# A change to a kernel

A Trainium2 kernel in raw Bass. Each change is traced through the code before it is run; then its result is given, and at the end why.

## The inputs

From the reference program:

~~~python
D_MODEL = 1024
BATCH = 1
SEQ = 512
DEPTH = 2
DEC_BATCH = 1
DEC_SEQ = 512
PAST_LEN = 128
N_META = 16
N_MIXERS = 2
N_ATTN_LAYERS = (DEPTH + 1) // 2
N_SSD_LAYERS = DEPTH // 2
EPS = 1e-6
MLA_HEADS = 16
QK_NOPE_DIM = 64
QK_ROPE_DIM = 32
QK_HEAD_DIM = QK_NOPE_DIM + QK_ROPE_DIM
V_HEAD_DIM = 64
Q_LORA_RANK = 384
KV_LORA_RANK = 256
ROPE_BASE = 10000.0
Q_BLOCK = 128
D_INNER = 2 * D_MODEL
SSD_HEAD_DIM = 64
SSD_HEADS = D_INNER // SSD_HEAD_DIM
SSD_GROUPS = 4
HEADS_PER_GROUP = SSD_HEADS // SSD_GROUPS
D_STATE = 128
D_CONV = 5
CONV_DIM = D_INNER + 2 * SSD_GROUPS * D_STATE
CHUNK = 128
META_PAD = CHUNK - N_META
FFN_HIDDEN = -(-8 * D_MODEL // (3 * 256)) * 256
kernel_name = 'hybrid_mla_ssd_encoder'
~~~

The reference program's inputs, by name, type and shape:

~~~text
x_prompt: float32 [1, 512, 1024]
x_sample: float32 [1, 512, 1024]
meta_tokens: float32 [16, 1024]
mix_norm: float32 [2, 1024]
ffn_norm: float32 [2, 1024]
mla_w_in: float32 [1, 1024, 672]
mla_q_norm: float32 [1, 384]
mla_kv_norm: float32 [1, 256]
mla_w_q_up: float32 [1, 384, 1536]
mla_w_kv_up: float32 [1, 256, 2048]
mla_q_head_norm: float32 [1, 96]
mla_k_head_norm: float32 [1, 96]
mla_w_out: float32 [1, 1024, 1024]
ssd_w_in: float32 [1, 1024, 5184]
ssd_conv_w: float32 [1, 5, 3072]
ssd_conv_b: float32 [1, 3072]
ssd_dt_bias: float32 [1, 2, 32]
ssd_a_log: float32 [1, 2, 32]
ssd_d: float32 [1, 32]
ssd_norm: float32 [1, 2048]
ssd_w_out: float32 [1, 2048, 1024]
ffn_w_gate: float32 [2, 1024, 2816]
ffn_w_up: float32 [2, 1024, 2816]
ffn_w_down: float32 [2, 2816, 1024]
final_norm: float32 [1024]
~~~

## The kernel

This version passes the check below. Parts that the changes do not touch are left out, as marked.

~~~python
import math
from contextlib import ExitStack, contextmanager
import numpy as np
import concourse.bass as bass
from concourse import mybir
F32 = mybir.dt.float32
F32R = mybir.dt.float32r
I32 = mybir.dt.int32
ALU = mybir.AluOpType
ACT = mybir.ActivationFunctionType
AX_X = mybir.AxisListType.X
AX_XY = mybir.AxisListType.XY
# ... lines 13 to 17 left out
L = N_META + SEQ
T = NSEQ * L
# ... lines 20 to 25 left out
KD = D_MODEL // P
EPS = 1e-6
HEADS, NOPE, ROPE, VD = 16, 64, 32, 64
QK = NOPE + ROPE
PAIRS = HEADS // 2
Q_RANK, KV_RANK = 384, 256
KQ, KKV = Q_RANK // P, KV_RANK // P
# ... lines 33 to 40 left out
F_STEPS = F_TILES // F_STEP
# ... lines 42 to 46 left out
HALF = 4
GC = HPG * SP_
SCAN = GROUPS * WIN
JOBS = 7
READS = 7
# ... lines 52 to 57 stand in the diff
FACTOR_BANKS = (2, 5)
SOON = 4
TURN_BANKS = (4, 6, 7, 4)
LAST_TURN_BANKS = (0, 1, 3, 4)
CW = 106
KB = 5
KW = NSEQ * KB
QHALF = L // 2
PER_HEAD = NSEQ * KB
A_SCORE, A_TURN, A_OUT, A_PREP, A_STAT = 0, 2, 4, 5, 7
TURN_DVE = 3
RING = 4
# ... lines 70 to 72 left out
U_MLA_IN = KQ + KKV + 1
# ... lines 74 to 80 left out
U0_OUT = U0_PAIR + PAIRS * U_PAIR
# ... lines 82 to 94 left out
KH = KD // 2
PRODUCT_PAIRS = 2 * (F_STEPS - 1)
# ... lines 97 to 101 left out
LAST_PAIR = PRODUCT_PAIRS - 1
def product_order():
    order = []
    for p in range(LAST_PAIR):
# ... lines 106 to 109 left out
    p = LAST_PAIR
# ... lines 111 to 116 left out
UP_TAKEN = {0: 1, 3: 2, 1: 3, 2: 4}
LAST_UP_TAKEN = {3: 1, 0: 2, 1: 3, 2: 4}
PRODUCTS = 7 * PRODUCT_PAIRS
DOWN_ORDER = (1, 5, 6, 3, 7, 2, 4)
DOWN_GROUPS = (F_STEPS - 1) // 2
# ... lines 122 to 127 stand in the diff
    return (base, base + 4) if p % 2 == 0 else (base + 3, base + 5)
def step_down(u0, i):
    return u0 + PLAIN + 6 * i + 1 if i < F_STEPS - 1 else u0 + PLAIN + 6 * i
# ... lines 131 to 137 stand in the diff
    def __init__(self, k, u0, v0):
        self.first, self.u0, self.v0, self.down = k == 0, u0, v0, v0 + PLAIN - 2
        self.w = L if self.first else SEQ
        self.n = NSEQ * self.w
        self.gain = ("ffn0", "ffn1")[k]
        self.parts = 2 if self.first else 1
        self.products = product_order()
        if not self.first:
            self.products += [(PRODUCT_PAIRS + sp, k) for sp in range(DOWN_PAIRS) for k in DOWN_ORDER]
        self.at = {x: t for t, x in enumerate(self.products)}
        self.ready = {5: 1, 7: 2, 6: 3, 4: 4} if self.first else {6: 1, 5: 2, 7: 3, 4: 4}
    def taken(self, p, q):
        if self.first or p % 2 == 0:
            return 4 * p + (LAST_TAKEN if p == LAST_PAIR else TAKEN)[q]
        return 4 * p + (LAST_UP_TAKEN if p == LAST_PAIR else UP_TAKEN)[q]
    def cut(self, ap):
        return ap.rearrange("p (h n) -> p h n", h=self.parts)
# ... lines 155 to 164 left out
for _name, _w in (("mix0", KD), ("ffn0", KD), ("mix1", KD), ("ffn1", KD), ("final", KD),
                  ("q_norm", KQ), ("kv_norm", KKV), ("q_head", 2), ("k_nope", 1), ("k_rope", 1),
# ... lines 167 to 180 left out
class Counts:
# ... lines 182 to 189 left out
    def want(self, sem, k=1):
        self.seen[sem.name] = self.seen.get(sem.name, 0) + k
        return self._value(0, sem)
    def ahead(self, sem, k=1):
        return self._value(0, sem) + k
    def adds(self, sem, k=1):
        self.made[sem.name] = self.made.get(sem.name, 0) + k
        return k
    def given(self, sem):
        assert self.made.get(sem.name, 0) > 0
# ... lines 200 to 223 left out
def prep_orders():
# ... lines 225 to 228 left out
    for j in range(HEADS - 1):
# ... lines 230 to 237 left out
            prep += [("v", nxt // 4, i) for i in range(len(V_PARTS))]
        if nxt % 2 and nxt + 1 < HEADS:
            prep += [("k", (nxt + 1) // 2, s) for s in both]
            stats.append(("k", (nxt + 1) // 2))
# ... lines 242 to 247 stand in the diff
def window_start(w):
    return w // CPS * L + N_META + w % CPS * CK if w < WIN else (w - WIN) * L
def real(ap):
    return seqs(ap)[:, :, N_META:]
def encoder(nc, tensors):
# ... lines 253 to 263 left out
    opd_d = nc.dram_tensor("opd", (OPERANDS, DOWN_GROUPS, P, F_STEP * SEQ), F32, kind="Internal").ap()
    keys_d = nc.dram_tensor("keyf", (PAIRS, 2 * KW, CW), F32, kind="Internal").ap()
# ... lines 266 to 269 left out
    H = sb("H", [P, KD, T])
# ... lines 271 to 280 left out
    MX, SSUM, SINV = (sb(n, [CW, RING]) for n in ("MX", "SSUM", "SINV"))
# ... lines 282 to 300 left out
    with ExitStack() as s:
        Chi, Clo = sb("Chi", [P, KQ + KKV, T], F32R, s), sb("Clo", [P, KQ + KKV, T], F32R, s)
# ... lines 303 to 306 left out
        with ExitStack() as s2:
            QR = sb("QR", [P, T], F32, s2)
            PR = [sb(f"PR{k}", [CW, L], F32, s2) for k in range(2)]
# ... lines 310 to 313 left out
    with ExitStack() as s:
        Ohi, Olo = sb("Ohi", [P, KD, T], F32R, s), sb("Olo", [P, KD, T], F32R, s)
    with ExitStack() as s:
# ... lines 317 to 323 left out
        with ExitStack() as s2:
            TFS.append([sb(f"TF{k}r", [P, 2, KH, SEQ], F32, s2) for k in range(1, 4)])
            SUMS = [[sb(n, [P, KH * P], F32, s2) for n in ("S1r", "S4r", "O6")]]
# ... lines 327 to 383 left out
        f.sg, f.hq = ([f.quarter(t, q) for q in range(4)] for t in ((GATE, SILU), (HID, SQ)))
# ... lines 385 to 445 left out
    PS = base.enter_context(nc.psum_tensor("PS", [P, 8, 512], F32))
# ... lines 447 to 479 left out
    hi_ready, u_ready = sem("hi_ready"), sem("u_ready")
# ... lines 481 to 484 left out
    prep_full, prep_taken, stats_full, stats_taken = (sem(n) for n in ("prep_full", "prep_taken", "stats_full", "stats_taken"))
# ... lines 486 to 489 left out
    sc_full, nb_ready, p_full, pt_full = (sem(n) for n in ("sc_full", "nb_ready", "p_full", "pt_full"))
    pt_vector, pt_scalar, rinv_ready = sem("pt_vector"), sem("pt_scalar"), sem("rinv_ready")
    ov_full, o_evicted, w_high = sem("ov_full"), sem("o_evicted"), sem("w_high")
    o_split = sem("o_split")
# ... lines 494 to 522 left out
    def _(sp):
# ... lines 524 to 629 left out
        def save_quadrant(f, p, q):
            sp.wait_ge(f.quad_taken.sem, f.quad_taken.at(f.taken(p, q)))
            tiles = hid_d[F_STEP * (p // 2 + 1):F_STEP * (p // 2 + 2)]
            sp.dma_start(f.quarter(tiles, q), f.hq[q]).then_inc(f.quad_out[q].sem, 16)
        def load_down(f, n):
# ... lines 635 to 638 left out
            for k in range(2):
                if n < 2:
                    sp.wait_ge(f.low_made.sem, f.low_made.at(f.at[LAST_PAIR, ((5, 2), (7, 4))[n][k]] + 1))
# ... lines 642 to 644 left out
        def load_factor_quarter(f, p, q):
            g, h = divmod(p - PRODUCT_PAIRS, 2)
# ... lines 647 to 650 left out
        def save_operand(f, p, k):
            i, at = p // 2, f.hq[{1: 0, 5: 1, 7: 2, 3: 3, 4: 1}.get(k, 0)]
            if k in (1, 2, 3):
                sp.wait_ge(f.quad_taken.sem, f.quad_taken.at(f.taken(p, {1: 0, 2: 2, 3: 3}[k])))
            else:
                sp.wait_ge(f.sum_taken.sem, f.sum_taken.at(4 * i + {5: 1, 7: 2, 6: 3, 4: 4}[k]))
            out = {1: f.quad_out[0], 5: f.quad_out[1], 4: f.quad_out[1], 7: f.quad_out[2], 3: f.quad_out[3],
                   6: f.t2_out, 2: f.b21_out}[k]
            sp.dma_start(opd_d[DOWN_ORDER.index(k), i // F_STEP][:, i % F_STEP * SEQ:(i % F_STEP + 1) * SEQ],
                         f.sg[2] if k == 2 else SUMS[1][2][:] if k == 6 else at).then_inc(out.sem, 16)
        def load_operand(f, g, o):
            k, steps = DOWN_ORDER[o], F_STEP * (g + 1)
            if g > 1:
                sp.wait_ge(f.prod_done.sem, f.prod_done.at(f.at[PRODUCT_PAIRS + 2 * g - 3, k] + 1))
            elif g or k == 4:
                sp.wait_ge(f.prod_done.sem, f.prod_done.at(PRODUCTS))
            else:
                sp.wait_ge(f.prod_done.sem, f.prod_done.at(f.at[LAST_PAIR, (6, 5, 7)[o // 2]] + 1))
# ... lines 669 to 673 left out
        def load_last_group(f):
            for k in range(F_STEP):
                sp.wait_ge(f.prod_done.sem, f.prod_done.at(f.at[PRODUCT_PAIRS + DOWN_PAIRS - 3, DOWN_ORDER[k]] + 1))
                sp.dma_start(f.plain_hidden[1][:, k, :].bitcast(F32), f.tile(hid_d[k])).then_inc(f.hid_in[k].sem, 16)
        def load_factors_down(f):
            for p in range(LAST_PAIR, PRODUCT_PAIRS + DOWN_PAIRS):
                g, h = divmod(p - PRODUCT_PAIRS, 2)
                for i, (k, q) in enumerate(((6, 0), (7, 2), (2, 1), (4, 3))):
                    sp.wait_ge(f.low_made.sem, f.low_made.at(f.at[p, k] + 1))
                    if p == LAST_PAIR and i == 0:
                        sp.wait_ge(f.sum_made.sem, f.sum_made.at(4 * PRODUCT_PAIRS))
                    if p + 1 < PRODUCT_PAIRS + DOWN_PAIRS:
                        load_factor_quarter(f, p + 1, q)
                    elif i in (2, 3):
                        load(step_down(f.u0, 0) + i - 2, (f.down + i) % 2)
# ... lines 689 to 694 stand in the diff
                if p == LAST_PAIR:
                    for o in range(OPERANDS - 1):
# ... lines 697 to 703 stand in the diff
        def load_hidden(f, g):
            if g == 0:
                sp.wait_ge(f.plain_out.sem, f.plain_out.at(16 * F_STEP))
                sp.wait_ge(f.prod_done.sem, f.prod_done.at(f.at[LAST_PAIR, 6] + 1))
            elif g == 1:
                sp.wait_ge(f.prod_done.sem, f.prod_done.at(len(f.products)))
            elif g < GROUPS_DOWN - 1:
# ... lines 711 to 716 left out
        def load_feed(f):
# ... lines 718 to 722 left out
            for p in range(PRODUCT_PAIRS if f.first else LAST_PAIR):
                more = p < LAST_PAIR
# ... lines 725 to 728 left out
                elif more:
# ... lines 730 to 740 left out
                if p and p % 2 == 0:
                    if f.first:
                        save_quadrant(f, p - 1, 1)
                    else:
                        save_operand(f, p - 1, 5)
                        save_operand(f, p - 1, 7)
# ... lines 747 to 749 left out
                if not f.first:
                    for k in (1, 3) if p % 2 else (6, 2, 4) if p else ():
                        save_operand(f, p - 1 + p % 2, k)
                elif p % 2:
# ... lines 754 to 762 left out
            save_quadrant(f, LAST_PAIR, 2)
            save_quadrant(f, LAST_PAIR, 1)
# ... lines 765 to 770 left out
        sp.wait_ge(qs_ready, HEADS)
# ... lines 772 to 810 left out
        for k in range(KD):
            sp.wait_ge(out_ready, k + 1)
            sp.dma_start(real_half(out_d[k], 1), real_half(H[:, k, :], 1)).then_inc(out_done, 16)
        sp.wait_ge(out_done, 16 * NSEQ * KD)
    @block.gpsimd
    def _(pool):
        c = Counts()
        def split(s, loads=1):
# ... lines 819 to 823 left out
            pool.tensor_tensor(Wlo[s][:], Wraw[s][:], Whi[s][:].bitcast(F32), ALU.subtract)\
# ... lines 825 to 843 left out
        pool.tensor_tensor(Whi[s][:, 0:2 * KKV], Wraw[s][:, 0:2 * KKV],
                           ones.unsqueeze(1).broadcast_to([P, 2 * KKV, P]), ALU.mult)\
            .then_inc(pool_steps, c.adds(pool_steps))
        pool.wait_ge(pool_steps, c.given(pool_steps))
        pool.tensor_tensor(Wlo[s][:, 0:2 * KKV], Wraw[s][:, 0:2 * KKV], Whi[s][:, 0:2 * KKV].bitcast(F32),
                           ALU.subtract).then_inc(w_full[s], c.adds(w_full[s]))
        for j in range(HEADS):
# ... lines 851 to 854 left out
        def low_factor(f, j):
            p, k = f.products[j]
            pool.wait_ge(f.high_made.sem, f.high_made.at(j + 1))
            pool.tensor_tensor(f.oplo[j % SLOTS], FIRST_S2 if (p, k) == (0, 6) else f.factors[k],
                               f.ophi[j % SLOTS].bitcast(F32), ALU.subtract).then_inc(f.low_made.sem, 1)
        def factor_sums(f, p):
# ... lines 861 to 865 left out
            pool.tensor_tensor(r21, r11, r21, ALU.subtract).then_inc(f.sum_made.sem, 1)
            pool.wait_ge(f.sum_made.sem, f.sum_made.at(4 * p + 2))
            pool.tensor_tensor(r11 if p else FIRST_S2, f.s1, r11, ALU.subtract).then_inc(f.sum_made.sem, 1)
        def fourth_sum(f, p):
# ... lines 870 to 872 left out
            pool.tensor_tensor(f.s4, f.raw[1], f.raw[0] if p else FIRST_S2, ALU.subtract).then_inc(f.sum_made.sem, 1)
        def split_feed(f):
            factor_sums(f, 0)
            fourth_sum(f, 0)
            for j, (p, k) in enumerate(f.products):
                if k == 6 and 0 < p < PRODUCT_PAIRS:
                    factor_sums(f, p)
                if 0 < p < PRODUCT_PAIRS and k == (5 if p == LAST_PAIR else 6):
                    fourth_sum(f, p)
                low_factor(f, j)
                if k == 1 and p >= PRODUCT_PAIRS:
                    factor_sums(f, p)
                    fourth_sum(f, p)
            for n in range(F_TILES if f.first else F_STEP):
# ... lines 887 to 892 stand in the diff
        for v in range(V_Z, V_OUT):
            split(v % 2, 2)
        def low_part(n):
            s = (V_OUT + n) % 2
            pool.wait_ge(raw_full[s], c.want(raw_full[s], 16))
            pool.wait_ge(whi_ready, n + 1)
            pool.tensor_tensor(Wlo[s][:], Wraw[s][:], Whi[s][:].bitcast(F32), ALU.subtract)\
# ... lines 900 to 980 left out
    def _(pe):
        c = Counts()
        now = {"slot": None, "release": None}
        def mm(out, lhsT, rhs, start=True, stop=True):
            ins = pe.matmul(out, lhsT, rhs, start=start, stop=stop, skip_group_check=True)
            if now["release"] is not None:
                ins.then_inc(w_free[now["release"]], c.adds(w_free[now["release"]]))
                now["release"] = None
            return ins
# ... lines 990 to 1005 left out
        def real_product(out, blocks, Xhi, Xlo, kts, at, ready=None, inside=None):
# ... lines 1007 to 1059 left out
        pe.wait_ge(u_ready, c.want(u_ready, KQ + KKV))
        def wait_prep(*use):
            n = PREP[use]
            if n:
                pe.wait_ge(prep_taken, n)
# ... lines 1065 to 1082 left out
        def project_k(p, s, bank=A_PREP):
# ... lines 1084 to 1088 left out
            project(pair(bank), s, range(2 * KQ, 2 * KQ + KKV), range(KQ, KQ + KKV)).then_inc(prep_full, 1)
        def project_q(x, s, part, bank=A_PREP):
            now["slot"] = unit_qk(x // 2) % 2
            of = range(x % 2 * KQ, x % 2 * KQ + KQ)
            if part == 0:
                if x:
                    wait_prep("q", x, s)
                project(pair(bank), s, of, range(KQ), 0, 5)
                return
            project(pair(bank), s, of, range(KQ), 5).then_inc(prep_full, 1)
            if x % 2 and s:
                now["release"] = now["slot"]
        def project_v(g, part, bank=A_PREP):
# ... lines 1102 to 1106 left out
            for w in range(*V_PARTS[part]):
                i = w - V_PARTS[part][0]
                for kt in range(KKV):
                    for p, (Xs, W) in enumerate(((Chi, Whi), (Chi, Wlo), (Clo, Whi))):
                        ins = mm(PS[0:CW, bank + i // 2, i % 2 * 2 * P:(i % 2 + 1) * 2 * P],
                                 Xs[:, KQ + kt, key_start(w):key_start(w) + CW], W[s][:, kt:2 * KKV:KKV, :],
                                 start=(kt == 0 and p == 0), stop=(kt == KKV - 1 and p == 2))
# ... lines 1114 to 1116 left out
        def spread(out, s, factor):
            for w, lo, hi in pieces[s]:
                at = key_start(w) - s * L
                ins = mm(out[:, lo // QHALF, lo % QHALF:lo % QHALF + hi - lo],
# ... lines 1121 to 1144 left out
        def turn_outputs(p, s):
            pe.wait_ge(o_evicted, 2 * PER_HEAD * p + PER_HEAD + KB * (s + 1))
            wait_prep("o", p, s)
            for b in range(KB):
                ins = pe.transpose(PS[:, A_PREP + b // 4, b % 4 * CW:(b % 4 + 1) * CW], O[p % 2][:, KB * s + b, :],
                                   ident[0:CW, 0:CW])
            ins.then_inc(prep_full, 1)
# ... lines 1152 to 1165 stand in the diff
            pe.wait_ge(p_full, t + 1)
            if t:
                pe.wait_ge(pt_vector, t)
                pe.wait_ge(pt_scalar, t)
            for b in range(KB):
                ins = pe.transpose(PS[0:CW, A_TURN + b // TURN_DVE, b % TURN_DVE * CW:(b % TURN_DVE + 1) * CW],
                                   PR[t % 2][:, key_start(b):key_start(b) + CW], ident[0:CW, 0:CW])
                if b in (TURN_DVE - 1, KB - 1):
                    ins.then_inc(pt_full, 1)
        def outputs(t):
            x, n = divmod(t, PER_HEAD)
# ... lines 1177 to 1180 left out
            if t % (4 * PER_HEAD) == 0:
                pe.wait_ge(prep_taken, PREP["v", x // 4, len(V_PARTS) - 1] + 1)
# ... lines 1183 to 1195 left out
        for n in range(NB):
            ins = mm(PS[:, 4 + n, 0:NT], pair_sum, CF[0][:, n * NT:(n + 1) * NT])
# ... lines 1198 to 1201 left out
        for s in range(NSEQ):
            pe.wait_ge(prep_taken, PREP["k", 0, s] + 1)
# ... lines 1204 to 1208 left out
        pe.wait_ge(prep_taken, PREP["q", 0, 1] + 1)
# ... lines 1210 to 1220 left out
        pe.wait_ge(prep_taken, PREP["ks", 0, 0] + 1)
        project_v(0, 3)
        for j in range(HEADS):
            nxt = j + 1
            for n in range(PER_HEAD):
                t = j * PER_HEAD + n
# ... lines 1227 to 1231 left out
                if nxt < HEADS:
# ... lines 1233 to 1261 left out
        def feed_forward(f, b0):
# ... lines 1263 to 1326 left out
            def down_product(t):
# ... lines 1328 to 1332 left out
                if sp % 2 == 0:
                    pe.wait_ge(f.operand_ready.sem, f.operand_ready.at(OPERANDS * g + o + 1))
                for x in range(2):
# ... lines 1336 to 1340 left out
                    elif (k, x) == (2, 0):
                        pe.wait_ge(f.sum_taken.sem, f.sum_taken.at(4 * (LAST_PAIR // 2) + 2))
# ... lines 1343 to 1353 left out
            def last_group():
                hi, lo = f.plain_hidden
                for m in range(KD):
# ... lines 1357 to 1360 left out
                    if m == 1:
                        pe.wait_ge(f.added.sem, f.added.at(FACTOR_TIMES * DOWN_PAIRS))
# ... lines 1363 to 1375 left out
            def down_group(n):
# ... lines 1377 to 1380 left out
                for m in range(KD):
# ... lines 1382 to 1385 left out
                    if n == 0 and m < 2:
                        pe.wait_ge(f.quad_taken.sem, f.quad_taken.at(f.taken(LAST_PAIR, 0 if m else 2)))
# ... lines 1388 to 1519 left out
        def cumulative_sums():
# ... lines 1521 to 1529 left out
            mm(PS[:, 6, 0:WINS * SHEADS], lower, A[:, 1].rearrange("p w h -> p (w h)")).then_inc(tab_full, 1)
# ... lines 1531 to 1589 left out
        def chunk_state(i, q):
# ... lines 1591 to 1594 left out
            mm(PS[:, bank, :], BTOK[i % 2][:, c_, :], XW[(JOBS * i + q) % 2][:]).then_inc(s_full, 1)
        def read_state(i, k, state):
            mm(PS[:, 5, :], CCH[i % 2][:, k * CK:(k + 1) * CK], state).then_inc(o_full, 1)
# ... lines 1598 to 1741 left out
    def _(act):
# ... lines 1743 to 1752 left out
        def gain_and_squares(gain, ready):
            for k in range(KD):
                ready(k)
                act.activation(Uhi[:, k, :], H[:, k, :], ACT.Copy, scale=col(gain, k))\
                    .then_inc(hi_ready, c.adds(hi_ready))
# ... lines 1758 to 1760 left out
        for k in range(KD):
            act.dma_start(H[:, k, :], x_d[k]).then_inc(x_in[k], 16)
# ... lines 1763 to 1768 left out
        for k in range(KD):
            act.wait_ge(x_in[k], c.want(x_in[k], 16))
            act.activation(Uhi[:, k, :], H[:, k, :], ACT.Copy, scale=col("mix0", k))\
                .then_inc(hi_ready, c.adds(hi_ready))
# ... lines 1773 to 1778 left out
        for m in range(KQ + KKV):
# ... lines 1780 to 1786 left out
            gain = col("q_norm", m) if m < KQ else col("kv_norm", m - KQ)
            act.activation(Chi[:, m, :], CF[b][:], ACT.Copy, scale=gain).then_inc(hi_ready, c.adds(hi_ready))
            squares(CF[b][:], sum_ready if m in (KQ - 1, KQ + KKV - 1) else sq_free)
# ... lines 1790 to 1801 left out
        def take_k(p, s, bank=A_PREP):
            halves = pair(bank)
            act.wait_ge(prep_full, PREP["k", p, s] + 1)
# ... lines 1805 to 1810 left out
            act.activation(of_seq(KR[0][0:NOPE, :], s), halves[0:NOPE], ACT.Copy, scale=col("k_nope")[0:NOPE])\
                .then_inc(prep_taken, 1)
        def take_q(x, s, bank=A_PREP):
            act.wait_ge(prep_full, PREP["q", x, s] + 1)
# ... lines 1815 to 1817 left out
            act.activation(of_seq(QR[:], s), pair(bank), ACT.Copy).then_inc(prep_taken, 1)
            act.wait_ge(prep_taken, PREP["q", x, s] + 1)
# ... lines 1820 to 1822 left out
        def high_q(x):
            act.wait_ge(q_turned, x + 1)
            if x >= 2:
                act.wait_ge(sc_full, (x - 1) * PER_HEAD)
            act.activation(QHI[x % 2][:], QR[:], ACT.Copy).then_inc(q_hi, 1)
        def high_k(x):
            if x:
                act.wait_ge(k_scaled, 2 * x)
            else:
                act.wait_ge(prep_taken, PREP["ks", 0, 1] + 1)
            if x >= 2:
                act.wait_ge(sc_full, (x - 1) * PER_HEAD)
            act.activation(KHI[x % 2][:], SS[:], ACT.Copy).then_inc(k_hi, 1)
        def high_weights(j):
            u = split_unit(j)
            s, n = u % 2, 2 * KKV if j % 4 == 2 else BLK
# ... lines 1839 to 1849 left out
                .then_inc(pt_scalar, 1)
        def exponentials_of(t):
            x, w = divmod(t, PER_HEAD)
            act.wait_ge(nb_ready, t + 1)
            if t >= 2:
# ... lines 1855 to 1861 stand in the diff
            x, w = divmod(t, PER_HEAD)
            act.wait_ge(ov_full, t + 1)
            act.wait_ge(rinv_ready, t + 1)
            if w == 0 and x >= 4:
                act.wait_ge(prep_full, PREP["o", x // 2 - 2, 1] + 1)
            act.activation(O[x // 2 % 2][:, w, x % 2 * VD:(x % 2 + 1) * VD], PS[0:CW, A_OUT, 0:VD], ACT.Copy,
                           scale=SINV[:, t % RING:t % RING + 1]).then_inc(o_evicted, 1)
        def take_outputs_of(p, s):
            act.wait_ge(prep_full, PREP["o", p, s] + 1)
            whole = (KB - 1) * CW
            act.activation(H[:, p, s * L:s * L + whole], PS[:, A_PREP, 0:whole], ACT.Copy)\
                .then_inc(act_steps, c.adds(act_steps))
            act.activation(H[:, p, s * L + whole:(s + 1) * L], PS[:, A_PREP + 1, CW - (L - whole):CW], ACT.Copy)\
                .then_inc(prep_taken, 1)
        def high_out(k):
            act.wait_ge(prep_taken, PREP["o", k, 1] + 1)
            act.wait_ge(act_steps, c.given(act_steps))
            act.activation(Ohi[:, k, :], H[:, k, :], ACT.Copy).then_inc(hi_ready, c.adds(hi_ready))
# ... lines 1880 to 1888 left out
        for j in range(HEADS):
            nxt = j + 1
            for n in range(PER_HEAD):
                t = j * PER_HEAD + n
                if nxt < HEADS:
# ... lines 1894 to 1898 left out
                    if nxt % 2 and nxt + 1 < HEADS and 7 <= n < 9:
                        take_k((nxt + 1) // 2, n - 7)
                elif n == 9:
                    take_outputs_of(PAIRS - 1, 0)
# ... lines 1903 to 1908 left out
                if nxt < HEADS:
# ... lines 1910 to 1913 left out
                elif n < PAIRS - 1:
# ... lines 1915 to 1917 left out
        t = HEADS * PER_HEAD
# ... lines 1919 to 1921 left out
        take_outputs_of(PAIRS - 1, 1)
        high_out(PAIRS - 1)
        act.wait_ge(o_split, c.want(o_split, KD))
        act.wait_ge(hi_ready, c.given(hi_ready))
        for k in range(KD):
            act.dma_start(H[:, k, :], x_d[k]).then_inc(x_in[k], 16)
# ... lines 1928 to 1964 left out
        def tap(f, t):
# ... lines 1966 to 1980 left out
            act.activation(f.cut((f.sg, f.hq)[p % 2][q]), f.bank(p, k), ACT.Copy).then_inc(f.tapped.sem, 1)
        def quadrant_silu(f, p, q):
            act.wait_ge(f.quad_taken.sem, f.quad_taken.at(f.taken(p, q)))
            act.activation(f.sg[q], f.sg[q], ACT.Silu).then_inc(f.quad_silu.sem, 1)
        def down_operand(f, g, o):
# ... lines 1986 to 1988 left out
            if g or o:
                act.wait_ge(f.operand_ready.sem, f.operand_ready.at(OPERANDS * g + o))
# ... lines 1991 to 1995 left out
        def feed_products(f):
# ... lines 1997 to 2021 left out
            for n in range(GROUPS_DOWN if f.first else 0):
                hi, lo = f.hidden[n]
                for k in range(min(HG, F_TILES - HG * n)):
                    act.wait_ge(f.hid_in[k].sem, f.hid_in[k].at(16 * (n + 1)))
                    if n == 0 and k == 0:
                        act.wait_ge(f.prod_done.sem, f.prod_done.at(f.at[LAST_PAIR, 5] + 1))
# ... lines 2028 to 2043 left out
        for k in range(KD):
            act.wait_ge(h_ready, c.want(h_ready))
            act.activation(Uhi[:, k, :], H[:, k, :], ACT.Copy, scale=col("mix1", k))\
                .then_inc(hi_ready, c.adds(hi_ready))
# ... lines 2048 to 2052 left out
        act.wait_ge(hi_ready, c.given(hi_ready))
# ... lines 2054 to 2080 left out
        for t in range(CONV_TILES + 1):
# ... lines 2082 to 2087 left out
            if t < KD:
                act.dma_start(saved_d[t], H[:, t, :]).then_inc(h_saved, 16)
# ... lines 2090 to 2099 left out
        act.activation(ROWS[:, 1], ROWS[:, 1], ACT.Exp).then_inc(exp_out, 1)
        act.wait_ge(exp_in, 1)
        act.activation(E1[:], E1[:], ACT.Exp, scale=-1.0).then_inc(exp_out, 1)
# ... lines 2103 to 2106 left out
        act.activation(E1[:], LND[:], ACT.Exp, scale=-1.0).then_inc(exp_out, 1)
        take_gates(1)
        act.wait_ge(exp_in, 3)
        act.activation(EXPC[:], CS_[:], ACT.Exp).then_inc(exp_out, 1)
        act.wait_ge(exp_in, 4)
        act.activation(WST[:, 0], WST[:, 0], ACT.Exp).then_inc(exp_out, 1)
        act.activation(WST[:, 1, 0:WIN], WST[:, 1, 0:WIN], ACT.Exp).then_inc(exp_out, 1)
        act.activation(DECAY[:], TOT[:], ACT.Exp).then_inc(exp_out, 1)
# ... lines 2115 to 2145 left out
        def exponentials(n):
            for h in range(2):
                act.wait_ge(cp_done, 2 * n + h + 1)
                act.activation(half(n, h), half(n, h), ACT.Exp).then_inc(e_ready, 1)
# ... lines 2150 to 2173 left out
        def high_half(s, k):
            act.wait_ge(h_ready, c.want(h_ready))
            act.activation(real_half(Uhi[:, k, :], s), real_half(H[:, k, :], s), ACT.Copy, scale=col("ffn1", k))\
                .then_inc(hi_ready, c.adds(hi_ready))
# ... lines 2178 to 2240 left out
        for s in range(NSEQ):
            act.wait_ge(h_half, s + 1)
            act.activation(real_half(SQRING[1][:], s), real_half(H[:, KD - 1, :], s), ACT.Square).then_inc(sq_half, 1)
# ... lines 2244 to 2250 left out
        for k in (0, 1, 4, 2, 5, 3, 6, 7):
# ... lines 2252 to 2255 left out
            act.dma_start(real_half(out_d[k], 0), real_half(H[:, k, :], 0)).then_inc(out_done, 16)
        act.wait_ge(out_done, 16 * NSEQ * KD)
    @block.vector
    def _(vec):
# ... lines 2260 to 2275 left out
        def low_u(k, gain):
            vec.wait_ge(hi_ready, c.want(hi_ready))
            vec.scalar_tensor_tensor(Ulo[:, k, :], H[:, k, :], col(gain, k), Uhi[:, k, :].bitcast(F32),
                                     ALU.mult, ALU.subtract).then_inc(u_ready, c.adds(u_ready))
# ... lines 2280 to 2303 left out
        def step(ins):
            ins.then_inc(vec_steps, c.adds(vec_steps))
            vec.wait_ge(vec_steps, c.given(vec_steps))
# ... lines 2307 to 2312 left out
        for m in range(KQ + KKV):
            vec.wait_ge(hi_ready, c.want(hi_ready))
            gain = col("q_norm", m) if m < KQ else col("kv_norm", m - KQ)
            vec.scalar_tensor_tensor(Clo[:, m, :], CF[m % 2][:], gain, Chi[:, m, :].bitcast(F32),
                                     ALU.mult, ALU.subtract).then_inc(u_ready, c.adds(u_ready))
# ... lines 2318 to 2363 left out
        def take_v(g, part, bank=A_PREP):
            w0, w1 = V_PARTS[part]
            vec.wait_ge(prep_full, PREP["v", g, part] + 1)
            if g >= 2:
                vec.wait_ge(ov_full, (4 * g - 4) * PER_HEAD)
            vec.tensor_tensor(V[g % 2][:, w0:w1, :, :].rearrange("p w e n -> p w (e n)"),
# ... lines 2370 to 2372 left out
                .then_inc(prep_taken, 1)
# ... lines 2374 to 2386 left out
        def query_factors(x, part):
            y = tok(K_QS + x % 2)
            if part == 0:
# ... lines 2390 to 2393 left out
                if x >= 2:
                    vec.wait_ge(p_full, (x - 1) * PER_HEAD)
# ... lines 2396 to 2409 left out
        def scale_first_keys(s, bank):
            vec.wait_ge(prep_full, PREP["ks", 0, s] + 1)
            vec.wait_ge(stats_full, STATS["k", 0] + 1)
            vec.tensor_tensor(of_seq(SS[:], s), of_seq(KR[0][:], s), pair(bank), ALU.mult).then_inc(prep_taken, 1)
        def scale_keys(x):
            vec.wait_ge(ks_in, 16 * x)
            vec.wait_ge(prep_taken, PREP["k", x // 2, 1] + 1)
# ... lines 2417 to 2425 left out
        def low_q(x):
            vec.wait_ge(q_hi, x + 1)
            vec.wait_ge(q_turned, x + 1)
            vec.tensor_tensor(QLO[x % 2][:], QR[:], QHI[x % 2][:].bitcast(F32), ALU.subtract).then_inc(q_lo, 1)
        def low_k(x):
            vec.wait_ge(k_hi, x + 1)
            vec.tensor_tensor(KLO[x % 2][:], SS[:], KHI[x % 2][:].bitcast(F32), ALU.subtract).then_inc(k_lo, 1)
        def low_weights(j):
            u = split_unit(j)
            s, n = u % 2, 2 * KKV if j % 4 == 2 else BLK
            vec.wait_ge(w_high, u - U0_PAIR - 1)
            vec.tensor_tensor(Wlo[s][:, 0:n], Wraw[s][:, 0:n], Whi[s][:, 0:n].bitcast(F32), ALU.subtract)\
                .then_inc(w_full[s], 1)
# ... lines 2439 to 2445 stand in the diff
                              -1.0, ALU.mult, ALU.mult).then_inc(nb_ready, 1)
        def take_turned(t):
            vec.wait_ge(pt_full, 2 * t + 1)
            if t >= 2:
                vec.wait_ge(ov_full, t - 1)
            vec.tensor_copy(PT[t % 2][:, 0:TURN_DVE, :],
                            PS[0:CW, A_TURN, 0:TURN_DVE * CW].rearrange("p (b q) -> p b q", q=CW)).then_inc(pt_vector, 1)
        def invert(t):
            vec.wait_ge(p_full, t + 1)
            if t >= RING:
                vec.wait_ge(o_evicted, t - RING + 1)
            vec.reciprocal(SINV[:, t % RING:t % RING + 1], SSUM[:, t % RING:t % RING + 1]).then_inc(rinv_ready, 1)
        def low_out(k):
            vec.wait_ge(hi_ready, c.want(hi_ready))
            vec.tensor_tensor(Olo[:, k, :], H[:, k, :], Ohi[:, k, :].bitcast(F32), ALU.subtract)\
                .then_inc(o_split, c.adds(o_split))
# ... lines 2462 to 2484 left out
        for j in range(HEADS):
            nxt = j + 1
            for n in range(PER_HEAD):
                t = j * PER_HEAD + n
                if n == 0 and j and j % 4 == 0:
                    take_v(j // 4, len(V_PARTS) - 1)
                if nxt < HEADS and nxt % 4 == 0 and n >= 7:
                    take_v(nxt // 4, n - 7)
                if nxt < HEADS and nxt % 2 == 0 and n == 3:
                    take_factors(nxt // 2)
                if nxt % 2 and nxt + 1 < HEADS and 7 <= n < 9:
# ... lines 2496 to 2501 left out
                if nxt < HEADS:
# ... lines 2503 to 2507 left out
                        turn_queries(nxt)
                    if n == (7 if nxt % 2 else 6):
                        low_q(nxt)
                    if n == (2 if nxt % 2 else 7):
# ... lines 2512 to 2519 stand in the diff
        take_turned(t - 1)
# ... lines 2521 to 2527 stand in the diff
            step(vec.tensor_scalar(v, sums, 1.0 / width, EPS, ALU.mult, ALU.add))
            rsqrt(r, v, tmp)
        def add_to_h(m, b, final):
            vec.wait_ge(to_vector[b], c.want(to_vector[b]))
            ins = vec.tensor_tensor(banks(H[:, m, :]), banks(H[:, m, :]), group(b), ALU.add)
# ... lines 2533 to 2543 left out
        def turned(f, dst, k, s, sub):
            return vec.scalar_tensor_tensor(dst, f.half(H[:, k, :], s), col(f.gain, k), sub, ALU.mult, ALU.subtract)
# ... lines 2546 to 2551 left out
        def third_difference(f):
            vec.wait_ge(f.t2_made.sem, f.t2_made.at(KH))
            vec.tensor_tensor(f.exact[7], f.exact[6], f.exact[7], ALU.subtract).then_inc(f.t3_made.sem, 1)
# ... lines 2555 to 2559 left out
        def low_operand(f, k):
            hi, lo = f.operands[k]
            vec.wait_ge(f.t_high.sem, f.t_high.at({5: 1, 6: 2, 7: 3, 4: 4}[k]))
            vec.tensor_tensor(lo, f.exact[k], hi.bitcast(F32), ALU.subtract).then_inc(f.t_ready.sem, 1)
# ... lines 2564 to 2581 left out
        def take_quadrant(f, p, q):
            k = ENDS[q]
            of, at, by = f.bank(p, 5 if q == 3 else k), f.cut((f.sg, f.hq)[p % 2][q]), f.cut(f.half(RMS, q % 2))
# ... lines 2585 to 2598 left out
            assert f.first or q in (0, 3)
            vec.tensor_tensor(at, ps, f.cut(f.sg[q]), ALU.mult).then_inc(f.quad_taken.sem, 1)
        def low_hidden(f, n, k):
            hi, lo = f.hidden[n] if f.first else f.plain_hidden
            vec.wait_ge(f.down_high.sem, f.down_high.at((HG * n if f.first else 0) + k + 1))
            vec.tensor_tensor(lo[:, k, :], lo[:, k, :].bitcast(F32), hi[:, k, :].bitcast(F32), ALU.subtract)\
                .then_inc(f.down_ready.sem, 1)
        def add_down(f, m, g, final):
            vec.wait_ge(to_vector[g], c.want(to_vector[g]))
            h = f.rows(H[:, m, :])
# ... lines 2609 to 2615 left out
        def take_up_b12(f, p):
            i, of, x = p // 2, f.bank(p, 3), PS[:, 2:3, :]
            vec.wait_ge(f.prod_done.sem, f.prod_done.at(f.at[p, 3] + 1))
            vec.wait_ge(f.tapped.sem, f.tapped.at(3 * p + 2))
            step(vec.tensor_tensor(of, f.cut(f.hq[1]), of, ALU.add))
            step(vec.tensor_tensor(x, of, f.cut(f.half(RMS, 1)), ALU.mult))
            vec.wait_ge(f.quad_silu.sem, f.quad_silu.at(4 * i + TAKEN[1]))
# ... lines 2623 to 2634 stand in the diff
            vec.tensor_tensor(t2, t3, b11, ALU.add).then_inc(f.sum_taken.sem, 1)
        def take_up_b21(f, p):
            i, of, b21 = p // 2, f.bank(p, 4), f.cut(f.sg[2])
            vec.wait_ge(f.prod_done.sem, f.prod_done.at(f.at[p, 4] + 1))
# ... lines 2639 to 2644 stand in the diff
            vec.tensor_tensor(f.cut(f.hq[1]), b21, f.cut(SUMS[1][2][:]), ALU.subtract).then_inc(f.sum_taken.sem, 1)
        def low_down(f, g, o):
            hi, lo = f.down_operands[g % 2][o]
            vec.wait_ge(f.operand_staged.sem, f.operand_staged.at(OPERANDS * g + o + 1))
            vec.tensor_tensor(lo, PS[:, 0:F_STEP, :], hi.bitcast(F32), ALU.subtract).then_inc(f.operand_ready.sem, 1)
        def add_product(f, sp, k):
            to = {1: ((0, 0),), 5: ((1, 1),), 6: ((0, 1),), 3: ((0, 1),), 7: ((1, 1),), 2: ((0, 0),), 4: ((1, 0),)}[k]
            for x in range(2):
                for row, s in to:
                    n, h = added_at(sp, k, x), f.half(H[:, HALF * (sp % 2) + 2 * row + x, :], s)
                    done = f.prod_done if x else f.half_done
                    vec.wait_ge(done.sem, done.at(f.at[PRODUCT_PAIRS + sp, k] + 1) if x else
                                done.at(OPERANDS * sp + DOWN_ORDER.index(k) + 1))
# ... lines 2658 to 2660 left out
        def last_tiles(f, b, after):
# ... lines 2662 to 2669 left out
            for s, ready in enumerate((tail_half, to_vector[b])):
                vec.wait_ge(ready, c.want(ready))
                h = real_half(H[:, KD - 1, :], s)
# ... lines 2673 to 2677 left out
        def first_feed(f, after):
            for p in range(LAST_PAIR):
                for q in (0, 3, 2, 1):
                    take_quadrant(f, p, q)
            take_quadrant(f, LAST_PAIR, 3)
            low_hidden(f, 0, 0)
            low_hidden(f, 0, 1)
            take_quadrant(f, LAST_PAIR, 2)
            low_hidden(f, 0, 2)
            low_hidden(f, 0, 3)
            for q in (0, 1):
                take_quadrant(f, LAST_PAIR, q)
# ... lines 2690 to 2698 left out
        def second_feed(f, after):
            for p in range(LAST_PAIR):
# ... lines 2701 to 2709 left out
            p = LAST_PAIR
# ... lines 2711 to 2719 left out
            add_product(f, 0, 5)
            low_down(f, 0, 4)
            add_product(f, 0, 6)
            take_up_b21(f, p)
# ... lines 2724 to 2730 stand in the diff
                if t in lows:
                    low_down(f, *lows[t])
                if t in LAST_GROUP_TIMES:
                    low_hidden(f, GROUPS_DOWN - 1, LAST_GROUP_TIMES.index(t))
            vec.wait_ge(f.added.sem, f.added.at(FACTOR_TIMES * DOWN_PAIRS))
# ... lines 2736 to 2765 left out
        for at, n, bank, x in ((0, WIN, 7, 0), (WIN, NSEQ, 6, 2 * SHEADS)):
# ... lines 2767 to 2825 left out
        at = WINS * SHEADS
# ... lines 2827 to 2930 left out
        def low_rows(r, j):
            vec.wait_ge(t_hi, CPS * r + j + 1)
            vec.scalar_tensor_tensor(YTlo[:, j, :], PS[:, turn_bank(r, j), :],
                                     col("ssd_norm", r // NSEQ * TILES_PER_GROUP + j),
                                     YThi[:, j, :].bitcast(F32), ALU.mult, ALU.subtract).then_inc(t_taken, 1)
# ... lines 2936 to 2968 left out
        def low_half(s, k):
            vec.wait_ge(hi_ready, c.want(hi_ready))
# ... lines 2971 to 3218 left out
~~~

## The check

Each version is built for the chip and then run in the instruction-level simulator with its race detector on. The run must end, and the outputs must be finite and agree with the reference within bounds. A version can fail by a data race, a semaphore race, a deadlock, NaN or inf, wrong values, a read of memory that it has not written, or a refusal by the build. The simulator fills memory that was never written with NaN and refuses most reads of bytes that still belong to an earlier tile.

## Change 1, to the kernel above

~~~diff
--- before.py
+++ after.py
@@ -52,6 +52,8 @@
 YSLOTS = 5
 HBACK = 4
 SUMS_TO_FFN1 = 6
+HIGHS_TO_OUT = KD + KQ + KKV
+POOL_OUT = 5
 ROWS_TO_FFN1 = 6
 WHI_TO_FFN1 = 36
 DVE_TILES = 4
@@ -122,6 +124,7 @@
 DOWN_PAIRS = 2 * DOWN_GROUPS
 OPERANDS = len(DOWN_ORDER)
 FACTOR_TIMES = 2 * OPERANDS
+OPERAND_SLOTS = (3, 6, 8, 10, 13, 15, 17)
 LAST_GROUP_TIMES = [PRODUCTS + FACTOR_TIMES * (DOWN_GROUPS - 1) + n for n in (8, 10)]
 def pair_units(u0, p):
     base = u0 + PLAIN + 6 * (p // 2)
@@ -131,7 +134,7 @@
 def quarter_loads(p):
     return p + 1 + max(p + 1 - PRODUCT_PAIRS, 0)
 def operand_time(g, o):
-    return PRODUCTS + o - 4 if g == 0 else PRODUCTS + FACTOR_TIMES * (g - 1) + 4 + 2 * o
+    return PRODUCTS + o - 4 if g == 0 else PRODUCTS + FACTOR_TIMES * (g - 1) + OPERAND_SLOTS[o]
 def added_at(sp, k, x):
     return FACTOR_TIMES * sp + 2 * DOWN_ORDER.index(k) + x + 1
 class Feed:
@@ -242,6 +245,9 @@
     prep += [("o", PAIRS - 1, s) for s in range(NSEQ)]
     return {n: i for i, n in enumerate(prep)}, {n: i for i, n in enumerate(stats)}
 PREP, STATS = prep_orders()
+def score_bank(t):
+    n = t - (HEADS - 1) * PER_HEAD
+    return A_PREP if n in (1, 3, 5, 7) else A_SCORE
 def split_unit(j):
     u = U0_PAIR + 3 * (j // 4) + 2 + j % 4
     return u if j % 4 < 3 and u < U0_PAIR + 3 * PAIRS // 2 else None
@@ -689,6 +695,9 @@
                     if p == PRODUCT_PAIRS and i == 0:
                         save_operand(f, LAST_PAIR, 1)
                         load_operand(f, 0, OPERANDS - 1)
+                    if p == PRODUCT_PAIRS and i == 2:
+                        save_operand(f, LAST_PAIR, 5)
+                        save_operand(f, LAST_PAIR, 7)
                     o = 4 * h + i
                     if p >= PRODUCT_PAIRS and g + 1 < DOWN_GROUPS and o < OPERANDS:
                         load_operand(f, g + 1, o)
@@ -697,7 +706,7 @@
                         load_operand(f, 0, o)
                     save_operand(f, LAST_PAIR, 3)
                 if p == PRODUCT_PAIRS:
-                    for k in (5, 7, 6, 2, 4):
+                    for k in (2, 6, 4):
                         save_operand(f, LAST_PAIR, k)
                 if p == PRODUCT_PAIRS + DOWN_PAIRS - 2:
                     load_last_group(f)
@@ -887,6 +896,9 @@
                 if n < 2:
                     pool.wait_ge(f.prod_done.sem, f.prod_done.at(len(f.products) - 3 + 3 * n))
                 split((f.down + n) % 2, 2 if f.first and n < HG * (GROUPS_DOWN - 1) else 1)
+        for k in range(POOL_OUT):
+            pool.wait_ge(hi_ready, HIGHS_TO_OUT + k + 1)
+            pool.tensor_tensor(Olo[:, k, :], H[:, k, :], Ohi[:, k, :].bitcast(F32), ALU.subtract).then_inc(o_split, 1)
         split_units(U0_OUT, U_OUT + PLAIN)
         split_feed(feeds[0])
         split_units(U0_DT, V_Z - U0_DT)
@@ -1152,14 +1164,16 @@
         def scores(t):
             x, n = divmod(t, PER_HEAD)
             if t:
-                pe.wait_ge(p_full, t)
+                pe.wait_ge(p_full, t - (score_bank(t) != score_bank(t - 1)))
+            if (x, n) == (HEADS - 1, 1):
+                pe.wait_ge(prep_taken, PREP["o", PAIRS - 1, 0])
             if n == 0:
                 for ready in (k_hi, k_lo, q_hi, q_lo):
                     pe.wait_ge(ready, x + 1)
             at, s = key_start(n), n // KB
             for i, (Q, K) in enumerate(((QHI, KHI), (QHI, KLO), (QLO, KHI))):
                 for h in range(2):
-                    ins = mm(PS[0:CW, A_SCORE + h, 0:QHALF], Q[x % 2][:, at:at + CW],
+                    ins = mm(PS[0:CW, score_bank(t) + h, 0:QHALF], Q[x % 2][:, at:at + CW],
                              K[x % 2][:, s * L + h * QHALF:s * L + (h + 1) * QHALF], start=(i == 0), stop=(i == 2))
             ins.then_inc(sc_full, 1)
         def turn_probs(t):
@@ -1855,7 +1869,7 @@
                 act.wait_ge(pt_full, 2 * (t - 1))
             if t >= RING:
                 act.wait_ge(rinv_ready, t - RING + 1)
-            act.activation(PR[t % 2][:].rearrange("p (h n) -> p h n", h=2), PS[0:CW, A_SCORE:A_SCORE + 2, 0:QHALF], ACT.Exp,
+            act.activation(PR[t % 2][:].rearrange("p (h n) -> p h n", h=2), PS[0:CW, score_bank(t):score_bank(t) + 2, 0:QHALF], ACT.Exp,
                            bias=MX[:, t % RING:t % RING + 1], scale=TOK[:, K_QS + x % 2, w:w + 1],
                            accum_out=SSUM[:, t % RING:t % RING + 1]).then_inc(p_full, 1)
         def evict(t):
@@ -2439,7 +2453,7 @@
         def maximum(t):
             x, w = divmod(t, PER_HEAD)
             vec.wait_ge(sc_full, t + 1)
-            step(vec.tensor_reduce(MX[:, t % RING:t % RING + 1], PS[0:CW, A_SCORE:A_SCORE + 2, 0:QHALF], AX_XY, ALU.max))
+            step(vec.tensor_reduce(MX[:, t % RING:t % RING + 1], PS[0:CW, score_bank(t):score_bank(t) + 2, 0:QHALF], AX_XY, ALU.max))
             if w == 0:
                 vec.wait_ge(qs_ready, x + 1)
             vec.tensor_scalar(MX[:, t % RING:t % RING + 1], MX[:, t % RING:t % RING + 1], TOK[:, K_QS + x % 2, w:w + 1],
@@ -2512,8 +2526,6 @@
                         low_k(nxt)
                     if n in ((6, 9) if nxt % 2 else (8, 9)):
                         query_factors(nxt, n == 9)
-                elif 4 <= n < 9:
-                    low_out(n - 4)
                 if j >= 0 and split_unit(j) is not None and n == (2 if j % 2 else 5):
                     low_weights(j)
         t = HEADS * PER_HEAD
@@ -2521,7 +2533,10 @@
         invert(t - 1)
         vec.wait_ge(pt_full, 2 * t)
         vec.wait_ge(ov_full, t)
-        for k in range(5, KD):
+        assert c.want(hi_ready, POOL_OUT) == HIGHS_TO_OUT + POOL_OUT
+        vec.wait_ge(o_split, POOL_OUT)
+        c.adds(o_split, POOL_OUT)
+        for k in range(POOL_OUT, KD):
             low_out(k)
         def window_factor(sums, width, w0=0):
             r, v, tmp = (RT[:, k, w0:w0 + sums.shape[1]] for k in range(3))
@@ -2623,12 +2638,16 @@
             vec.tensor_tensor(x, x, f.cut(f.sg[1]), ALU.mult).then_inc(f.quad_taken.sem, 1)
         def up_sums(f, p):
             i, x, b11, b22 = p // 2, PS[:, 2:3, :], f.cut(f.hq[0]), f.cut(f.hq[3])
-            t1, t3, t2 = f.cut(f.hq[1]), f.cut(f.hq[2]), f.cut(SUMS[1][2][:])
+            t1, t3 = f.cut(f.hq[1]), f.cut(f.hq[2])
             vec.wait_ge(f.quad_taken.sem, f.quad_taken.at(f.taken(p, 1)))
             vec.tensor_tensor(t1, x, b11, ALU.subtract).then_inc(f.sum_taken.sem, 1)
             if i:
                 vec.wait_ge(f.quad_out[2].sem, f.quad_out[2].at(16 * i))
             vec.tensor_tensor(t3, b22, x, ALU.subtract).then_inc(f.sum_taken.sem, 1)
+            if p < LAST_PAIR:
+                third_sum(f, p)
+        def third_sum(f, p):
+            i, b11, t3, t2 = p // 2, f.cut(f.hq[0]), f.cut(f.hq[2]), f.cut(SUMS[1][2][:])
             vec.wait_ge(f.sum_taken.sem, f.sum_taken.at(4 * i + 2))
             if i:
                 vec.wait_ge(f.t2_out.sem, f.t2_out.at(16 * i))
@@ -2639,6 +2658,10 @@
             step(vec.tensor_tensor(of, of, f.cut(f.half(RMS, 0)), ALU.mult))
             vec.wait_ge(f.quad_silu.sem, f.quad_silu.at(4 * i + TAKEN[2]))
             vec.tensor_tensor(b21, of, b21, ALU.mult).then_inc(f.quad_taken.sem, 1)
+            if p < LAST_PAIR:
+                last_sum(f, p)
+        def last_sum(f, p):
+            i, b21 = p // 2, f.cut(f.sg[2])
             vec.wait_ge(f.quad_taken.sem, f.quad_taken.at(f.taken(p, 2)))
             vec.wait_ge(f.sum_taken.sem, f.sum_taken.at(4 * i + 3))
             vec.wait_ge(f.quad_out[1].sem, f.quad_out[1].at(16 * (2 * i + 1)))
@@ -2724,7 +2747,9 @@
             low_down(f, 0, 5)
             add_product(f, 0, 3)
             low_down(f, 0, 6)
-            lows = {operand_time(g, o): (g, o) for g in range(1, DOWN_GROUPS) for o in range(OPERANDS)}
+            third_sum(f, p)
+            last_sum(f, p)
+            lows = {operand_time(g, o) + 1: (g, o) for g in range(1, DOWN_GROUPS) for o in range(OPERANDS)}
             for t in range(f.at[PRODUCT_PAIRS, 7], len(f.products)):
                 p, k = f.products[t]
                 add_product(f, p - PRODUCT_PAIRS, k)
~~~

### Trace

1. Diff in order.
 - New constants `HIGHS_TO_OUT`, `POOL_OUT = 5` and `OPERAND_SLOTS`.
 - `operand_time` for g ≥ 1 becomes `PRODUCTS + FACTOR_TIMES * (g - 1) + OPERAND_SLOTS[o]`.
 - `score_bank` puts four last-head score tiles in banks 5 and 6; `scores`, `exponentials_of` and `maximum` use it.
 - SP saves operands 5 and 7 of `LAST_PAIR` earlier, then 2, 6, 4.
 - Pool makes `Olo[:, 0..4]` and increments `o_split`; the vector engine drops those and waits for 5.
 - `third_sum` and `last_sum` are split out and run later for `LAST_PAIR`.
 - `lows` is keyed by `operand_time(g, o) + 1`.

2. Sizes. NSEQ is 2 (`x_prompt` and `x_sample`), L = 528, `PER_HEAD` = 10. `FFN_HIDDEN` = 11 * 256 = 2816, so 22 tiles of 128. `save_operand` indexes `i // F_STEP` and `i % F_STEP * SEQ`, which suits F_STEP = 2: F_STEPS = 11, `PRODUCT_PAIRS` = 20, `PRODUCTS` = 140, `DOWN_GROUPS` = 5, `DOWN_PAIRS` = 10, `OPERANDS` = 7, `FACTOR_TIMES` = 14, and 210 products in the second feed.

3. Scores. The last head is t = 150..159; t = 151, 153, 155, 157 go to bank 5. `scores(151)` waits `p_full >= 150`; bank 5 was last a prep bank, and `prep_taken >= PREP["o", PAIRS - 1, 0]` covers every earlier prep tile. `scores(152)` waits 151, so exp(150) has left bank 0. `scores(153)` waits 152, so exp(151) has left bank 5. `scores(158)` waits 157, covering 156; `scores(159)` sees two equal banks and waits 159. Is MX's ring of 4 still safe? `sc_full` for t implies exp(t-2) is done, and slot t%4 was last read by exp(t-4). Ordered.

4. `turn_outputs(7, 0)` also writes banks 5 and 6. Its `o_evicted >= 155` does not by itself cover exp(157), but `turn_probs(157)` waits `p_full >= 158` and `scores(159)` waits 159. The exact call position is left out; the act side takes the result at `n == 9`, which fits a place behind one of those waits, though this is not proved.

5. Pool's `Olo`. `hi_ready` is raised by act: 8 for mix0, 5 for Chi, so 13 = `HIGHS_TO_OUT`, and `high_out(k)` makes 14 + k. H is complete before `high_out`, which waits `prep_taken` and `act_steps`. The subtract is SBUF to SBUF, legal for GpSimd. Act's reload of H waits `o_split` for KD = 8, so Pool's reads precede it.

6. Could two writers of `o_split` make a semaphore race? The vector engine does `vec.wait_ge(o_split, POOL_OUT)` before its first own increment, and `c.adds(o_split, POOL_OUT)` keeps the count. Values 1..5 come from Pool only, 6..8 from the vector engine after it. The assert gives 13 + 5 = 18 from the printed `low_u` and Clo waits. Olo's slot reuses attention memory: Olo[0] and Olo[1] fall at 33792 and 38016 B, on Clo tiles 3 and 4 if both stacks start at one base. Those were read by projections finished before the last head, and `hi_ready` comes from act, which already took the last projection tiles. What lies under Olo[2..4] is left out.

7. `third_sum` and `last_sum`. For p < `LAST_PAIR` the same instructions follow in the same order, with the same waits. For `LAST_PAIR` they move behind `low_down(f, 0, 6)`. SP's `save_operand` of 6 and 4 waits `sum_taken` values 3 and 4, and those saves now come after 5 and 7, which need 1 and 2. PE's `sum_taken.at(4 * (LAST_PAIR // 2) + 2)` needs only the first two sums, still made in `up_sums`. No cycle shows here.

8. `lows`. Which times does the dictionary hold? Relative to 140, group 1 (g - 1 = 0): slots 3, 6, 8, 10, 13, 15, 17 plus 1 give 4, 7, 9, 11, 14, 16, 18. Group 2 adds 14: 18, 21, 23, 25, 28, 30, 32. Group 3: 32, 35, .., 46. Group 4: 46, .., 60. The loop starts at `f.at[PRODUCT_PAIRS, 7]` = 144, so the first key is in range, and 200 is below 210.

9. Key 158 is produced twice: by (1, 6) as 140 + 17 + 1, and by (2, 0) as 140 + 14 + 3 + 1. The comprehension runs g outside o, so (2, 0) overwrites (1, 6). Likewise (3, 0) replaces (2, 6) at 172, and (4, 0) replaces (3, 6) at 186. The former spacing gave 4 + 12 = 16 against 18, with no clash.

10. Does another line perform `low_down(f, 1, 6)`? `second_feed` prints direct calls only for group 0, and the loop makes one call per key, `low_down(f, *lows[t])`. With 4 * 7 = 28 pairs and three clashes, 25 calls remain.

11. Semaphore values. Group 0 raises `operand_ready` to 7; group 1's o = 0..5 raises it to 13. At t = 158 the vector engine calls `low_down(f, 2, 0)` and waits `operand_staged` ≥ 15. Act's `down_operand(f, 2, 0)` waits `operand_ready` ≥ 7 * 2 + 0 = 14. The only printed increment to 14 would be the lost `low_down(f, 1, 6)`. If act stages in full order, `operand_staged` stops at 14; if its schedule is a dictionary with the same clash, it stops lower. In both cases the vector engine sits at 15.

12. PE meets it too: operand 6 of group 1 waits `operand_ready.at(7 + 6 + 1)` = 14 and holds 13. Vector waits for act, act for vector, PE for vector. Nothing printed can raise the count, on any schedule.

13. Forecast. Scores and Olo are ordered by printed waits wherever the lines show, leaving only unseen placements as possible faults. The clash of slot 17 with 14 + 3 is certain and drops three operand splits, so the second feed-forward should stop with vector, act and PE waiting on each other.

Verdict before the run: it deadlocks (chance of passing: 4 in 100).

### Result

The version deadlocked.

~~~text
DeadlockException: Deadlock detected!
simulate(): machine quiescent with 14 timeline(s) still parked — deadlock:
  Core 0: DVE waits for ACT, ACT waits for DVE.
  The program has branches, so an instruction said to be still to come may never run.
  Core 0: DVE is stuck at I-35954 (TensorTensor, kernel.py:2672): kap_ready (Sem209) is 22 and must be >= 23. ACT I-29220 (Activation, kernel.py:2005) would add 1, but ACT is stuck at it; 20 more instructions would add to it.
  Core 0: ACT is stuck at I-29220 (Activation, kernel.py:2005): kx_done (Sem216) is 45
~~~

## Trying a fix

Steps 8 to 11 found it: `kap_ready`, awaited at `low_down`'s line 2672, fits `operand_staged`, 22 and 23 being staged 14 and 15. ACT's 20 more, its stuck one and 14 made give all 35, so only `lows` loses pairs. Seven slots need spacing two modulo 14; act's former times supply it.

~~~diff
--- before.py
+++ after.py
@@ -125,5 +125,5 @@
 OPERANDS = len(DOWN_ORDER)
 FACTOR_TIMES = 2 * OPERANDS
-OPERAND_SLOTS = (3, 6, 8, 10, 13, 15, 17)
+OPERAND_SLOTS = (4, 6, 8, 10, 12, 14, 16)
 LAST_GROUP_TIMES = [PRODUCTS + FACTOR_TIMES * (DOWN_GROUPS - 1) + n for n in (8, 10)]
 def pair_units(u0, p):
~~~

The keys become 5, 7, .., 17 and then 19, so 28 distinct keys give 28 splits, the last at 199 of 210. Staging times return to those of the passing kernel, while each split stays one product later, ahead of the next staging. Operand 6 is split before its product at relative time 20. The risk is a left-out line that ties a bank or buffer to these times, or a late race that the deadlock hid. Chance of passing: 77 in 100.

The patched version passed the check.

The run confirms that the patched version passes; it was not run on a chip. All 28 splits are issued, so the patch cures the fault. It gives up the new table's spacing: `OPERAND_SLOTS` now equals the former `4 + 2 * o`, and only the split's `+ 1` stays of the retiming. "Seven slots need spacing two modulo 14" is false: the keys must be distinct and keep the order of the entries, but need not be two apart. That ACT stages at these times was guessed.

## Why change 1 failed

The rule comes from the code: a dict keeps one value per key, and consecutive groups are `FACTOR_TIMES` = 14 apart. No offset of one group may therefore equal an offset of the next group plus 14, as slot 17 equals 3 + 14. Distinct keys are not enough here: ACT stages (g, o) only at `operand_ready` of `OPERANDS * g + o`, so a group's last split must also come before the next group's first. Before the change the offsets ran from 4 to 16, and the next group began at 18, which kept every key distinct.

A chip would hang as well: the missing increments are absent from the instruction streams, and the Trainium skill's page "Debugging Trainium Hangs" lists unsatisfiable semaphore waits as a cause (not run).

The trace in hindsight. Step 9 decided it, by laying out the keys across the group boundary; steps 10 and 11 carried it to the stopped counts.

Step 11 left open whether ACT stages in full order. The count of 20 further increments settles that ACT's program holds all 35 stagings, so its stop at 14 is the right branch. PE's stop in step 12 follows from `operand_ready.at(OPERANDS * g + o + 1)`, but the printed message names only DVE and ACT.

Step 4 rested on a left-out call position, and step 6 left what lies under Olo[2..4] open. The patched version keeps both new arrangements, so the check accepts them; that says nothing of the chip. F_STEP = 2 in step 2 was inferred; 35 operands agree with it.

To carry over. When a change retimes entries of a schedule built as a dict that keeps one entry per key, compute the keys across the group boundary: two equal keys make an entry and its semaphore increment vanish silently. Where waits count the entries in order, the keys must also keep that order.
